# A change to a kernel

A Trainium2 kernel in Tile. Each change is traced through the code before it is run; then its result is given, and at the end why.

## The inputs

From the reference program:

~~~python
D_MODEL = 2048
BATCH = 1
SEQ = 256
DEPTH = 1
HEAD_DIM = 128
GRID_W = 64
Q_BLOCK = 128
A_Q_HEADS = 8
A_KV_HEADS = 2
A_GROUP = A_Q_HEADS // A_KV_HEADS
B_HEADS = 8
WIN_ROWS_MAX = 8
WIN_COLS = 16
A_WIDTH = A_Q_HEADS * HEAD_DIM
B_WIDTH = B_HEADS * HEAD_DIM
MIX_WIDTH = A_WIDTH + B_WIDTH
A_KV_WIDTH = A_KV_HEADS * HEAD_DIM
IN_WIDTH = A_WIDTH + 2 * A_KV_WIDTH + 3 * B_WIDTH
D_FF = 4 * D_MODEL
PLE_DIM = 256
ROPE_THETA = 10000.0
ROPE_AXIS_DIM = HEAD_DIM // 2
NORM_EPS = 1e-6
CTX_LEN = 256
D_CONV = D_MODEL // 2
CONV_WIDTH = 31
CONV_PAD = (CONV_WIDTH - 1) // 2
D_HGRN = D_MODEL // 2
HGRN_HEAD_DIM = 128
HGRN_HEADS = D_HGRN // HGRN_HEAD_DIM
HGRN_CHUNK = 64
D_FF_2 = 4 * D_MODEL
N_MOD = 6
EPS = 1e-6
D_IN = 5 * D_HGRN + 2 * D_CONV + 2 * D_MODEL
_drawn_inputs = setup_inputs
def setup_inputs(seed=0):
    out = dict(first_inputs(seed))
    for name, value in second_inputs(seed + 1).items():
        if name != "x":
            out[name + "_2"] = value
    return out
def setup_inputs(seed=0):
    import zlib
    import numpy as np
    out = dict(_drawn_inputs(seed))
    spreads = {}
    factors = {'q_norm': 3.73,
     'k_norm': 3.203,
     'pre_ple_norm': 5.635,
     'ctx_2': 8.0,
     'c_ctx_2': 8.0,
     'b_mod_2': 3.637,
     'norm_pre_mix_2': 5.952,
     'norm_post_mix_2': 7.9,
     'norm_pre_mlp_2': 6.643,
     'norm_post_mlp_2': 7.849,
     'conv_dw_b_2': 64.0,
     'conv_ln_g_2': 64.0,
     'conv_ln_b_2': 200.0,
     'hgrn_lb_logits_2': 8.0,
     'hgrn_norm_g_2': 8.0}
    for name, (base, spread) in spreads.items():
        noise = np.random.default_rng([zlib.crc32(name.encode()), seed]).standard_normal(out[name].shape)
        drawn = base * np.exp(spread * noise) if base else spread * noise
        out[name] = __import__('jax').numpy.asarray(drawn.astype(out[name].dtype))
    for name, factor in factors.items():
        out[name] = (out[name] * factor).astype(out[name].dtype)
    return out
~~~

## The kernel

This version passes the check below. Parts that the changes do not touch are left out, as marked.

~~~python
import math
from collections import deque
from contextlib import ExitStack
import numpy as np
import concourse.bacc as bacc
import concourse.bass as bass
import concourse.tile as tile
from concourse import bass_utils, mybir
from concourse._compat import with_exitstack
F32 = mybir.dt.float32
F32R = mybir.dt.float32r
U8 = mybir.dt.uint8
AF = mybir.ActivationFunctionType
ALU = mybir.AluOpType
AX = mybir.AxisListType
P = 128
T = 256
D = 2048
KT = D // P
FF = 8192
NB = 512
HD = 128
EPS = 1e-6
SCALE = 1.0 / math.sqrt(HD)
NEG = -1.0e30
GRID_W = 64
CONV_W = 31
LOOK_DMA = 6
LOOK_SPLIT = 2
CREDIT = 1.5
VEC_OPS = 2
COLS = {}
def _col_layout():
    off = 0
    for name, n in (
        ("pre_mix_norm", 16), ("pre_mlp_norm", 16), ("pre_ple_norm", 16),
        ("norm_pre_mix_2", 16), ("norm_pre_mlp_2", 16), ("norm_post_mix_2", 16), ("norm_post_mlp_2", 16), ("c_2", 16), ("c_ctx_2", 16),
        ("b_mod_2", 96), ("conv_dw_b_2", 8), ("conv_ln_g_2", 8), ("conv_ln_b_2", 8),
        ("hgrn_norm_g_2", 8), ("hgrn_lb_logits_2", 32), ("conv_dw_w_2", 8 * CONV_W),
    ):
        COLS[name] = (off, n)
        off += n
    return off
NCOLS = _col_layout()
class Lhs:
    def __init__(self):
        self.parts, self.ready = {}, set()
    def put(self, k0, hi, lo):
        for i in range(hi.shape[1]):
            self.parts[k0 + i] = (hi[:, i], lo[:, i])
    def __getitem__(self, kt):
        return self.parts[kt]
class Unit:
    def __init__(self, mode, w, lhs, evac=None, kts=None, first=True, last=True, ps=None, pre=None):
        self.mode, self.w, self.lhs, self.evac = mode, w, lhs, evac
        self.kts = list(kts) if kts is not None else list(range(w.shape[0] // P))
        self.first, self.last, self.pre = first, last, pre
        self.ps = ps if ps is not None else {}
@with_exitstack
def tile_two_blocks(ctx: ExitStack, tc: tile.TileContext, a: dict):
    nc = tc.nc
    PS = bass.MemoryType.PSUM
    pool = lambda n, b, **kw: ctx.enter_context(tc.tile_pool(name=n, bufs=b, **kw))
    cp = pool("cp", 1)
    big = pool("big", 7)
    mid = pool("mid", 2)
    tmp = pool("tmp", 4)
    t2p = pool("t2p", 4)
    stp = pool("stp", 16)
    drp = pool("drp", 1, space=bass.MemoryType.DRAM)
    vap = pool("vap", 1)
    rawp = pool("rawp", 5)
    hip = pool("hip", 3)
    lop = pool("lop", 3)
    accp = pool("accp", 2, space=PS)
    msp = pool("msp", 4, space=PS)
    ctx.enter_context(tc.manual_schedule())
    act, dve, pool_e, pe = nc.scalar, nc.vector, nc.gpsimd, nc.tensor
    cnt = [0]
    x1_scratch = drp.tile([T, D], F32, name="x1_scratch")
    def nm(s):
        cnt[0] += 1
        return f"{s}_{cnt[0]}"
    def slot(dt=F32):
        return big.tile([P, 4096], dt, tag="big", name=nm("big"))
    def slot8(dt=F32):
        return mid.tile([P, 2048], dt, tag="mid", name=nm("mid"))
    def t4(dt=F32):
        return tmp.tile([P, 1024], dt, tag="tmp", name=nm("tmp"))
    def t2():
        return t2p.tile([P, 512], F32, tag="t2", name=nm("t2"))
    def st(n):
        return stp.tile([P, 16], F32, tag="st", name=nm("st"))[:, 0:n]
    def bank():
        return msp.tile([P, 512], F32, tag="ms", name=nm("ms"))
    def lhs16(lhs):
        h, l = slot(F32R), slot(F32R)
        lhs.put(0, h.rearrange("p (k t) -> p k t", t=T), l.rearrange("p (k t) -> p k t", t=T))
        return lhs
    def lhs_pair(lhs, k0, t):
        s = t.rearrange("p (a k t) -> p a k t", a=2, t=T)
        lhs.put(k0, s[:, 0], s[:, 1])
        return s[:, 0], s[:, 1]
    def stt(out, in0, scalar, in1, op0=ALU.mult, op1=ALU.add):
        dve.scalar_tensor_tensor(out, in0, scalar, in1, op0=op0, op1=op1)
    def tt(out, in0, in1, op):
        dve.tensor_tensor(out=out, in0=in0, in1=in1, op=op)
    def ts(out, in0, s1, s2=None, op0=ALU.mult, op1=None):
        if op1 is None:
            dve.tensor_scalar(out, in0, s1, None, op0=op0)
        else:
            dve.tensor_scalar(out, in0, s1, s2, op0=op0, op1=op1)
    def actf(out, in_, func, **kw):
        act.activation(out=out, in_=in_, func=func, **kw)
    def f32(ap):
        return ap.bitcast(F32)
    cols = cp.tile([P, NCOLS], F32, name="cols")
    ident = cp.tile([P, P], F32, name="ident")
    ones = cp.tile([P, P], F32, name="ones")
    hmask = cp.tile([P, 14, 64], U8, name="hmask")
    nhalf = cp.tile([P, 1], F32, name="nhalf")
    modc = cp.tile([P, 128], F32, name="modc")
    silc = cp.tile([P, 32], F32, name="silc")
    lbt = cp.tile([P, 32], F32, name="lbt")
    sblk = cp.tile([P, 64], F32, name="sblk")
    def col(name, i=None):
        o, n = COLS[name]
        return cols[:, o:o + n] if i is None else cols[:, o + i:o + i + 1]
    lanes = {"a": deque(), "b": deque(), "c": deque()}
    credit = [0.0]
    def run_lane(k):
        q = lanes[k]
        if not q:
            return False
        try:
            credit[0] -= next(q[0]) or 0.0
        except StopIteration:
            q.popleft()
            return run_lane(k)
        return True
    def tick():
        credit[0] = min(credit[0] + CREDIT, 1.5)
        run_lane("a")
        for _ in range(VEC_OPS if len(vops) < 12 else 4):
            if vops:
                vops.popleft()()
        for k in ("c", "b"):
            if credit[0] > 0:
                run_lane(k)
    def flush(ks="acb"):
        while any(run_lane(k) for k in ks):
            pass
    def need(lhs, kt):
        while kt not in lhs.ready:
            assert any(run_lane(k) for k in "acb"), "operand never made"
    def rms_pow(out, ss, n):
        tmpv = st(out.shape[1])
        ts(tmpv, ss, 1.0 / n, EPS, ALU.mult, ALU.add)
        pool_e.tensor_tensor(out=out, in0=tmpv, in1=nhalf.to_broadcast([P, out.shape[1]]), op=ALU.pow)
    def split_into(lhs, kt, src):
        hi, lo = lhs[kt]
        actf(hi, src, AF.Copy)
        tt(lo, src, f32(hi), ALU.subtract)
    def tr_block(src, b, lhs, s1, b1=None):
        for pr in range(2):
            pb = bank().rearrange("p (j t) -> p j t", j=2)
            for j in range(2):
                kt = 4 * b + 2 * pr + j
                for h in range(2):
                    pe.transpose(pb[:, j, h * P:(h + 1) * P], src[:, h, kt * P:(kt + 1) * P], ident)
            for j in range(2):
                kt = 4 * b + 2 * pr + j
                hi, lo = lhs[kt]
                if b1 is None:
                    actf(hi, pb[:, j], AF.Copy, scale=s1[:, kt:kt + 1])
                    stt(lo, pb[:, j], s1[:, kt:kt + 1], f32(hi), ALU.mult, ALU.subtract)
                else:
                    actf(hi, pb[:, j], AF.Identity, scale=s1[:, kt:kt + 1], bias=b1[:, kt:kt + 1])
                    y = t2()[:, 0:T]
                    ts(y, pb[:, j], s1[:, kt:kt + 1], b1[:, kt:kt + 1], ALU.mult, ALU.add)
                    tt(lo, y, f32(hi), ALU.subtract)
                lhs.ready.add(kt)
    subs = []
    def add(u):
        for i in range(0, len(u.kts), 2):
            subs.append((u, i, min(2, len(u.kts) - i)))
    raws, his, los = {}, {}, {}
    def emit_dma(i):
        u, k0, n = subs[i]
        raw = rawp.tile([P, 2, NB], F32, tag="raw", name=nm("raw"))
        r0 = u.kts[k0] * P
        nc.sync.dma_start(out=raw[:, 0:n], in_=u.w[r0:r0 + n * P, :].rearrange("(k p) n -> p k n", p=P))
        raws[i] = raw
    def emit_split(i):
        u, k0, n = subs[i]
        raw = raws.pop(i)
        hi = hip.tile([P, 2, NB], F32R, tag="whi", name=nm("whi"))
        lo = lop.tile([P, 2, NB], F32R, tag="wlo", name=nm("wlo"))
        actf(hi[:, 0:n], raw[:, 0:n], AF.Copy)
        tt(lo[:, 0:n], raw[:, 0:n], f32(hi[:, 0:n]), ALU.subtract)
        his[i], los[i] = hi, lo
    def emit_vec(i):
        u, k0, n = subs[i]
        u.evac(u, raws.pop(i), k0, n)
    def emit_mm(i):
        u, k0, n = subs[i]
        if k0 == 0:
            if u.pre is not None:
                u.pre()
            if u.first:
                u.ps["t"] = accp.tile([P, 1024], F32, tag="acc", name=nm("acc"))
        ps = u.ps["t"]
        hi, lo = his.pop(i), los.pop(i)
        for j in range(n):
            kt = u.kts[k0 + j]
            need(u.lhs, kt)
            xh, xl = u.lhs[kt]
            first = u.first and k0 + j == 0
            last = u.last and k0 + j == len(u.kts) - 1
            if u.mode == "nat":
                for h in range(2):
                    o = ps[:, h * NB:(h + 1) * NB]
                    sl = slice(h * P, (h + 1) * P)
                    pe.matmul(o, lhsT=xh[:, sl], rhs=hi[:, j], start=first, stop=False)
                    pe.matmul(o, lhsT=xh[:, sl], rhs=lo[:, j], start=False, stop=False)
                    pe.matmul(o, lhsT=xl[:, sl], rhs=hi[:, j], start=False, stop=last)
            else:
                for b in range(4):
                    o = ps[:, b * T:(b + 1) * T]
                    sl = slice(b * P, (b + 1) * P)
                    pe.matmul(o, lhsT=hi[:, j, sl], rhs=xh, start=first and b % 2 == 0, stop=False)
                    pe.matmul(o, lhsT=hi[:, j, sl], rhs=xl, start=False, stop=False)
                    pe.matmul(o, lhsT=lo[:, j, sl], rhs=xh, start=False, stop=last and b % 2 == 1)
        if k0 + n == len(u.kts) and u.evac is not None:
            u.evac(ps)
    h = slot().rearrange("p (s d) -> p s d", s=2)
    xin = a["x"][0].rearrange("(s p) d -> p s d", p=P)
    nc.scalar.dma_start(out=cols, in_=a["cols"])
    nc.scalar.dma_start(out=ident, in_=a["ident"])
    for b in range(4):
        nc.sync.dma_start(out=h[:, :, b * NB:(b + 1) * NB], in_=xin[:, :, b * NB:(b + 1) * NB])
    dve.memset(ones, 1.0)
    dve.memset(nhalf, -0.5)
    lhs_in = lhs16(Lhs())
    def rowtile(dst, src, n):
        pool_e.dma_start(out=dst, in_=src.rearrange("(o n) -> o n", o=1).to_broadcast([P, n]))
    rstd0 = cp.tile([P, 2], F32, name="rstd0")
    rstd1 = cp.tile([P, 2], F32, name="rstd1")
    att = slot()
    qaT = att[:, 0:2048].rearrange("p (h t) -> p h t", h=8)
    kaT = att[:, 2048:2560].rearrange("p (h t) -> p h t", h=2)
    va = att[:, 2560:3072].rearrange("p (s c) -> p s c", s=2)
    tabs = att[:, 3072:4096].rearrange("p (k s d) -> p k s d", k=4, s=2)
    def start_task():
        ss = st(8)
        for b in range(4):
            tr_block(h, b, lhs_in, col("pre_mix_norm"))
            for s in range(2):
                actf(t2(), h[:, s, b * NB:(b + 1) * NB], AF.Square, accum_out=ss[:, s * 4 + b:s * 4 + b + 1])
            yield 0.0
        s2 = st(2)
        dve.tensor_reduce(out=s2, in_=ss.rearrange("p (s b) -> p s b", s=2), axis=AX.X, op=ALU.add)
        rms_pow(rstd0, s2, D)
        yield 0.0
    def prep_task():
        lg = col("hgrn_lb_logits_2").rearrange("p (d l h) -> p d l h", d=2, l=2)
        mx, e0, e1 = st(16), st(16), st(16)
        v = lambda x: x.rearrange("p (d h) -> p d h", d=2)
        tt(v(mx), lg[:, :, 0], lg[:, :, 1], ALU.max)
        tt(v(e0), lg[:, :, 0], v(mx), ALU.subtract)
        tt(v(e1), lg[:, :, 1], v(mx), ALU.subtract)
        actf(e0, e0, AF.Exp)
# ... lines 273 to 293 left out
    def ev_scaled(dst, ps, rstd):
        for s in range(2):
            actf(dst[:, s], ps[:, s * NB:(s + 1) * NB], AF.Copy, scale=rstd[:, s:s + 1])
# ... lines 297 to 321 left out
    def tr_heads(nat, c0, nh, dstT):
        for p0 in range(0, nh, 2):
            pb = bank().rearrange("p (j t) -> p j t", j=2)
            for j in range(2):
                for s in range(2):
                    c = c0 + (p0 + j) * HD
                    pe.transpose(pb[:, j, s * P:(s + 1) * P], nat[:, s, c:c + HD], ident)
            actf(dstT[:, p0:p0 + 2], pb, AF.Copy)
            yield 0.0
# ... lines 331 to 354 left out
                for s in range(2):
                    pe.matmul(pb[:, s], lhsT=qT[:, s * P:(s + 1) * P], rhs=kT, start=True, stop=True)
                w = t2().rearrange("p (s k) -> p s k", s=2)
                src, sc = pb, SCALE
                if bias is not None:
                    row = lambda z: z.rearrange("p s (r c) -> p (s r) c", c=GRID_W)
                    stt(row(w), row(pb), SCALE, row(bias)[:, :, ::-1], ALU.mult, ALU.add)
                    src, sc = w, 1.0
                mx, sm = st(2), st(2)
                dve.tensor_reduce(out=mx, in_=src, axis=AX.X, op=ALU.max)
                ts(mx, mx, -sc)
                for s in range(2):
                    actf(w[:, s], src[:, s], AF.Exp, scale=sc, bias=mx[:, s:s + 1], accum_out=sm[:, s:s + 1])
                dve.reciprocal(out=sm, in_=sm)
                for s in range(2):
                    ts(w[:, s], w[:, s], sm[:, s:s + 1])
                pt[i] = w
            yield 1.5 if bias is None else 2.1
    nats = {}
    def ev_qa(u):
        def f(ps):
            nat = t4().rearrange("p (s c) -> p s c", s=2)
            ev_scaled(nat, ps, rstd0)
            lanes["b"].append(norm_rope_task(nat, 0, 4, 0, qaT[:, 4 * u:4 * u + 4]))
        return f
    def ev_kva(ps):
        nat = t4().rearrange("p (s c) -> p s c", s=2)
        ev_scaled(nat, ps, rstd0)
        dve.tensor_copy(va, nat[:, :, 256:512])
        lanes["b"].append(norm_rope_task(nat, 0, 2, 2, kaT))
        lanes["b"].append(heads_task([(i, qaT[:, i], kaT[:, i // 4], va[:, :, (i // 4) * HD:(i // 4 + 1) * HD], None)
                                      for i in range(8)]))
    grp = {}
    def ev_b(g, which):
        def f(ps):
            if which == 0:
                s = slot()
                grp[g] = dict(q=s[:, 0:1024].rearrange("p (h t) -> p h t", h=4),
                              k=s[:, 1024:2048].rearrange("p (h t) -> p h t", h=4),
                              v=s[:, 2048:3072].rearrange("p (s c) -> p s c", s=2),
                              m=s[:, 3072:3584].rearrange("p (s k) -> p s k", s=2))
                b8 = slot8()
                grp[g]["b"] = b8.rearrange("p (h s k) -> p h s k", h=4, s=2)
                t = a["bias_flip"]
                bv = b8.rearrange("p (h s r c) -> p h s r c", h=4, s=2, r=4)
                for hh in range(4):
                    for s in range(2):
                        for rl in range(2):
                            src = bass.AP(t.tensor, t.offset + (4 * g + hh) * 465 + (7 - 2 * s - rl) * 31 + 15 - 63,
                                          [[1, 64], [31, 4], [1, 64]])
                            pool_e.dma_start(out=bv[rl * 64:rl * 64 + 64, hh, s], in_=src)
                pool_e.dma_start(out=grp[g]["m"], in_=a["wmask"])
            gd = grp[g]
            if which == 2:
                ev_scaled(gd["v"], ps, rstd0)
                for hh in range(4):
                    tt(gd["b"][:, hh], gd["b"][:, hh], gd["m"], ALU.add)
                lanes["b"].append(heads_task([(8 + 4 * g + i, gd["q"][:, i], gd["k"][:, i],
                                               gd["v"][:, :, i * HD:(i + 1) * HD], gd["b"][:, i]) for i in range(4)]))
                return
            nat = t4().rearrange("p (s c) -> p s c", s=2)
            ev_scaled(nat, ps, rstd0)
            lanes["b"].append(tr_heads(nat, 0, 4, gd["q" if which == 0 else "k"]))
        return f
    w_in = a["w_in"][0]
    nsl = lambda w, c0: w[:, c0:c0 + NB]
    add(Unit("nat", nsl(w_in, 0), lhs_in, ev_qa(0)))
    add(Unit("nat", nsl(w_in, 512), lhs_in, ev_qa(1)))
    add(Unit("nat", nsl(w_in, 1024), lhs_in, ev_kva))
    for g in range(2):
        for which in range(3):
            add(Unit("nat", nsl(w_in, 1536 + 1024 * which + 512 * g), lhs_in, ev_b(g, which)))
    w_o = a["w_o"][0]
    S = {}
    def new_mix():
        S["mix"] = slot().rearrange("p (s d) -> p s d", s=2)
        S["ss"] = st(8)
    def ev_mix(nb, after=None):
        def f(ps):
            if nb == 0:
                new_mix()
            pv = ps.rearrange("p (s c) -> p s c", s=2)
            for s in range(2):
                actf(t2(), pv[:, s], AF.Square, accum_out=S["ss"][:, s * 4 + nb:s * 4 + nb + 1])
            tt(S["mix"][:, :, nb * NB:(nb + 1) * NB], pv, gain(nb), ALU.mult)
            if nb == 3:
                after()
        return f
    def resid_rs():
        s2, rs = st(2), st(2)
        dve.tensor_reduce(out=s2, in_=S["ss"].rearrange("p (s b) -> p s b", s=2), axis=AX.X, op=ALU.add)
        rms_pow(rs, s2, D)
        return rs
    def upd(dst, mix, rs, b):
        for s in range(2):
            sl = slice(b * NB, (b + 1) * NB)
            stt(dst[:, s, sl], mix[:, s, sl], rs[:, s:s + 1], h[:, s, sl], ALU.mult, ALU.add)
    def resid_task(rs, lhs, gcol, rstd_out):
        mix = S["mix"]
        upd(h, mix, rs, 0)
        upd(h, mix, rs, 1)
        for b in range(4):
            tr_block(h, b, lhs, gcol)
            if b < 2:
                upd(h, mix, rs, b + 2)
            yield 0.0
        ss = st(2)
        for s in range(2):
            actf(mix[:, s], h[:, s], AF.Square, accum_out=ss[:, s:s + 1])
        rms_pow(rstd_out, ss, D)
        yield 0.0
    def load_row(src, nb):
        t = t2()
        rowtile(t, src[nb * NB:(nb + 1) * NB], NB)
        S["gain", nb] = t
    def gain(nb):
        return S.pop(("gain", nb)).rearrange("p (o c) -> p o c", o=1).to_broadcast([P, 2, NB])
    def after_wo():
        rs = resid_rs()
        lhs16(u_lhs)
        lanes["a"].append(resid_task(rs, u_lhs, col("pre_mlp_norm"), rstd1))
    u_lhs = Lhs()
    psA, psB = {}, {}
    row_o = lambda nb: (lambda: load_row(a["post_mix_norm"][0], nb))
    add(Unit("nat", nsl(w_o, 0), mixT, None, kts=range(0, 12), last=False, ps=psA))
    add(Unit("nat", nsl(w_o, 512), mixT, None, kts=range(0, 12), last=False, ps=psB, pre=row_o(0)))
    add(Unit("nat", nsl(w_o, 0), mixT, ev_mix(0), kts=range(12, 16), first=False, ps=psA, pre=row_o(1)))
    add(Unit("nat", nsl(w_o, 512), mixT, ev_mix(1), kts=range(12, 16), first=False, ps=psB))
    add(Unit("nat", nsl(w_o, 1024), mixT, ev_mix(2), pre=row_o(2)))
    add(Unit("nat", nsl(w_o, 1536), mixT, ev_mix(3, after_wo), pre=row_o(3)))
    def mlp(w_up, w_dn, lhs, pre0, pre_last, evac_last):
        chunks = {}
        dl = [Lhs() for _ in range(4)]
        def ev_up(c, u):
            def f(ps):
                if u == 0:
                    chunks[c] = lhs_pair(dl[c // 2], 8 * (c % 2), slot(F32R))
                hi, lo = (z[:, 4 * u:4 * u + 4] for z in chunks[c])
                r = t4()
                actf(r, ps, AF.Relu)
                actf(r, r, AF.Square)
                rv = r.rearrange("p (k t) -> p k t", t=T)
                actf(hi, rv, AF.Copy)
                tt(lo, rv, f32(hi), ALU.subtract)
                k0 = 8 * (c % 2) + 4 * u
                dl[c // 2].ready.update(range(k0, k0 + 4))
            return f
        def ev_dn(d, nb):
            def f(ps):
                if d == 0 and nb == 0:
                    new_mix()
                pv = ps.rearrange("p (s c) -> p s c", s=2)
                dst = S["mix"][:, :, nb * NB:(nb + 1) * NB]
                if d == 0:
                    actf(dst, pv, AF.Copy)
                else:
                    tt(dst, dst, pv, ALU.add)
                if d == 3:
                    evac_last(nb, dst)
            return f
        def up(c):
            return [Unit("T", nsl(w_up, c * 1024 + u * NB), lhs, ev_up(c, u), pre=pre0 if c == 0 and u == 0 else None)
                    for u in range(2)]
        def down(d):
            wd = w_dn[d * 2048:(d + 1) * 2048, :]
            return [Unit("nat", nsl(wd, nb * NB), dl[d], ev_dn(d, nb), pre=pre_last(nb) if d == 3 else None)
                    for nb in range(4)]
        units = up(0) + up(1) + up(2) + down(0) + up(3) + up(4) + down(1) + up(5) + up(6) + down(2) + up(7) + down(3)
        return units
    def mlp_last(nb, dst, after):
        for s in range(2):
            actf(t2(), dst[:, s], AF.Square, accum_out=S["ss"][:, s * 4 + nb:s * 4 + nb + 1])
        tt(dst, dst, gain(nb), ALU.mult)
        if nb == 3:
            after()
    vec_units = []
    vops = deque()
    def ev_vec(blk, with_ctx, st_):
        def f(u, raw, k0, n):
            def op(j, kt, c):
                def g():
                    if kt == 0 and c == 0:
                        st_["acc"] = vap.tile([P, 1024], F32, tag="vacc", name=nm("vacc")).rearrange(
                            "p (c n) -> p c n", c=2)
                    acc = st_["acc"][:, c]
                    sc = silc[:, c * 16 + kt:c * 16 + kt + 1]
                    if kt == 0:
                        ts(acc, raw[:, j], sc)
                    else:
                        stt(acc, raw[:, j], sc, acc, ALU.mult, ALU.add)
                    if kt == 15 and c == int(with_ctx):
                        lanes["a"].append(finish_vec(blk, with_ctx, st_["acc"]))
                return g
            for j in range(n):
                for c in range(2 if with_ctx else 1):
                    vops.append(op(j, u.kts[k0 + j], c))
        return f
    def finish_vec(blk, with_ctx, acc):
        sec, nb = blk // 4, blk % 4
        o = COLS["b_mod_2"][0] + blk * 4
        yield 0.0
        pb = bank()
        for c in range(2 if with_ctx else 1):
            for j in range(4):
                pe.matmul(pb[:, c * 4 + j:c * 4 + j + 1], lhsT=acc[:, c, j * P:(j + 1) * P], rhs=ones[:, 0:1],
                          start=True, stop=True)
        yield 0.0
        for c in range(2 if with_ctx else 1):
            dst = {0: 0, 1: 16, 2: 96, 3: 64, 4: 80, 5: 112}[sec] + (32 if c else 0) + nb * 4
            tt(modc[:, dst:dst + 4], pb[:, c * 4:c * 4 + 4], cols[:, o:o + 4], ALU.add)
            if sec in (2, 5):
                g = col("norm_post_mix_2" if sec == 2 else "norm_post_mlp_2")[:, nb * 4:nb * 4 + 4]
                tt(modc[:, dst:dst + 4], modc[:, dst:dst + 4], g, ALU.mult)
    def gate_row_task(c0, nb):
        dg = t2()
        for j in range(4):
            ts(dg[:, j * P:(j + 1) * P], ident, modc[:, c0 + nb * 4 + j:c0 + nb * 4 + j + 1])
        S["gain", nb] = t2()
        yield 0.5
        yield 0.0
        pb = bank()
        for j in range(4):
            pe.matmul(pb[:, j * P:(j + 1) * P], lhsT=ones, rhs=dg[:, j * P:(j + 1) * P], start=True, stop=True)
        actf(S["gain", nb], pb, AF.Copy)
        yield 0.0
    w_mod = a["w_mod_2"][0]
    vec_subs = {}
    for blk in range(24):
        u = Unit("vec", nsl(w_mod, blk * NB), None, None)
        u.evac = ev_vec(blk, blk < 8, {})
        vec_subs[blk] = [(u, i, 2) for i in range(0, 16, 2)]
    vec_all = [x for blk in [*range(8), *range(12, 20), *range(8, 12), *range(20, 24)] for x in vec_subs[blk]]
    def add_mixed(units, every, n=None):
        n = len(vec_all) if n is None else n
        vecs = [vec_all.pop(0) for _ in range(min(n, len(vec_all)))]
        add_list(units, vecs, every)
    def add_list(units, vecs, every):
        k = 0
        for u in units:
            for i in range(0, len(u.kts), 2):
                subs.append((u, i, min(2, len(u.kts) - i)))
                k += 1
                if vecs and k >= every:
                    k -= every
                    subs.append(vecs.pop(0))
        subs.extend(vecs)
    def silu_c():
        cc = cols[:, COLS["c_2"][0]:COLS["c_2"][0] + 32]
        actf(silc, cc, AF.Sigmoid)
        tt(silc, silc, cc, ALU.mult)
    rstd2 = cp.tile([P, 2], F32, name="rstd2")
    def after_mlp1():
        r1sq, rr, s2 = st(2), st(2), st(2)
        tt(r1sq, rstd1, rstd1, ALU.mult)
        dve.tensor_reduce(out=s2, in_=S["ss"].rearrange("p (s b) -> p s b", s=2), axis=AX.X, op=ALU.add)
        tt(s2, s2, r1sq, ALU.mult)
        tt(s2, s2, r1sq, ALU.mult)
        rms_pow(rr, s2, D)
        tt(rr, rr, r1sq, ALU.mult)
        lhs16(g_lhs)
        lanes["a"].append(resid_task(rr, g_lhs, col("pre_ple_norm"), rstd2))
    def before_ple(nb):
        def f():
            load_row(a["post_mlp_norm"][0], nb)
            if nb == 0:
                lanes["a"].append(p_task())
        return f
    def before_gate(nb):
        def f():
            load_row(a["post_ple_norm"][0], nb)
            if nb == 0:
                lanes["b"].append(ctx_task())
        return f
    g_lhs = Lhs()
    mlp1 = mlp(a["w_up"][0], a["w_down"][0], u_lhs, silu_c,
               before_ple,
               lambda nb, dst: mlp_last(nb, dst, after_mlp1))
    add_mixed(mlp1, 2.6, 96)
    p_lhs = Lhs()
    E = {}
    def p_task():
        pn = t2().rearrange("p (s c) -> p s c", s=2)
        pool_e.dma_start(out=pn, in_=a["p"][0, 0].rearrange("(s p) c -> p s c", p=P))
        yield 0.0
        pl = t4(F32R).rearrange("p (a k t) -> p a k t", a=2, k=2)
        p_lhs.put(0, pl[:, 0], pl[:, 1])
        pb = bank().rearrange("p (k t) -> p k t", k=2)
        for k in range(2):
            for s in range(2):
                pe.transpose(pb[:, k, s * P:(s + 1) * P], pn[:, s, k * P:(k + 1) * P], ident)
            split_into(p_lhs, k, pb[:, k])
        p_lhs.ready.update((0, 1))
        yield 0.7
    def ev_proj(nb):
        def f(ps):
            if nb == 0:
                E["e"] = slot().rearrange("p (s d) -> p s d", s=2)
            actf(E["e"][:, :, nb * NB:(nb + 1) * NB], ps.rearrange("p (s c) -> p s c", s=2), AF.Copy)
        return f
    def ev_gate(nb):
        def f(ps):
            if nb == 0:
                S["mix"] = E["e"]
                S["ss"] = st(8)
            sg = t4().rearrange("p (s c) -> p s c", s=2)
            for s in range(2):
                actf(sg[:, s], ps[:, s * NB:(s + 1) * NB], AF.Sigmoid, scale=rstd2[:, s:s + 1])
            dst = S["mix"][:, :, nb * NB:(nb + 1) * NB]
            tt(dst, dst, sg, ALU.mult)
            mlp_last(nb, dst, after_gate)
        return f
    w_proj = a["w_ple_proj"][0]
    add_proj = [Unit("nat", nsl(w_proj, nb * NB), p_lhs, ev_proj(nb)) for nb in range(4)]
    for u in add_proj:
        add(u)
    w_gate = a["w_ple_gate"][0]
    for nb in range(4):
        add(Unit("nat", nsl(w_gate, nb * NB), g_lhs, ev_gate(nb),
                 pre=before_gate(nb)))
    x_lhs = Lhs()
    c_lhs = Lhs()
    s_m, s_c, s_f = sblk[:, 0:16], sblk[:, 16:32], sblk[:, 32:48]
    def mk_scale(dst, sc0, gname):
        stt(dst, modc[:, sc0:sc0 + 16], 1.0, col(gname), ALU.add, ALU.mult)
    def norm_mod_task(src, xn, lhs, s1, b1):
        ss, rs = st(8), st(2)
        for b in range(4):
            for s in range(2):
                sl = slice(b * NB, (b + 1) * NB)
                actf(t2(), src[:, s, sl], AF.Square, accum_out=ss[:, s * 4 + b:s * 4 + b + 1])
        s2 = st(2)
        dve.tensor_reduce(out=s2, in_=ss.rearrange("p (s b) -> p s b", s=2), axis=AX.X, op=ALU.add)
        rms_pow(rs, s2, D)
        yield 0.2
        for b in range(4):
            sl = slice(b * NB, (b + 1) * NB)
            for s in range(2):
                ts(xn[:, s, sl], src[:, s, sl], rs[:, s:s + 1])
            if b == 0:
                yield 0.7
        for b in range(4):
            tr_block(xn, b, lhs, s1, b1)
            yield 2.6
    def ctx_task():
        cn = slot().rearrange("p (s d) -> p s d", s=2)
        pool_e.dma_start(out=cn, in_=a["ctx_2"][0].rearrange("(s p) d -> p s d", p=P))
        mk_scale(s_m, 16, "norm_pre_mix_2")
        mk_scale(s_c, 48, "norm_pre_mix_2")
        for _ in range(8):
            yield 0.0
        lhs16(c_lhs)
        yield from norm_mod_task(cn, cn, c_lhs, s_c, modc[:, 32:48])
    w2 = a["w_in_2"][0]
    S0 = {}
    C = {}
    def lb_col(d, hd):
        return lbt[:, d * 8 + hd:d * 8 + hd + 1], lbt[:, 16 + d * 8 + hd:16 + d * 8 + hd + 1]
    def forget(f, ps, d, g):
        actf(f, ps, AF.Sigmoid)
        for i in range(4):
            lb, omlb = lb_col(d, 4 * g + i)
            fi = f[:, i * T:(i + 1) * T]
            ts(fi, fi, omlb, lb, ALU.mult, ALU.add)
    def ctx_state_task(g, d, f):
        f3 = f.rearrange("p (h t) -> p h t", t=T)
        pr = t4()
        p3 = pr.rearrange("p (h t) -> p h t", t=T)
        z = t2()[:, 0:T]
        dve.memset(z, 0.0)
        for i in range(4):
            fi, pi = (f3[:, i, ::-1], p3[:, i, ::-1]) if d == 0 else (f3[:, i], p3[:, i])
            dve.tensor_tensor_scan(out=pi, data0=fi, data1=z, initial=1.0, op0=ALU.mult, op1=ALU.add)
            yield 0.6
        ts(f, f, -1.0, 1.0, ALU.mult, ALU.add)
        if d == 0:
            tt(f3[:, :, 0:T - 1], f3[:, :, 0:T - 1], p3[:, :, 1:T], ALU.mult)
        else:
            tt(f3[:, :, 1:T], f3[:, :, 1:T], p3[:, :, 0:T - 1], ALU.mult)
        yield 1.7
        kT = t4().rearrange("p (s c) -> p s c", s=2)
        for s in range(2):
            pb = bank()
            for i in range(4):
                pe.transpose(pb[:, i * P:(i + 1) * P], f3[:, i, s * P:(s + 1) * P], ident)
            actf(kT[:, s], pb, AF.Copy)
        yield 0.0
        pb = bank()
        v = C[g]
        for i in range(4):
            c = slice(i * P, (i + 1) * P)
            for s in range(2):
                pe.matmul(pb[:, c], lhsT=kT[:, s, c], rhs=v[:, s, c], start=s == 0, stop=s == 1)
        if "t" not in S0:
            S0["t"] = slot8().rearrange("p (d h c) -> p d h c", d=2, h=8)
        actf(S0["t"][:, d, 4 * g:4 * g + 4], pb.rearrange("p (h c) -> p h c", h=4), AF.Copy)
        yield 0.0
    def ev_ctx(g, which):
        def f(ps):
            if which == 0:
                C[g] = t4().rearrange("p (s c) -> p s c", s=2)
                actf(C[g], ps.rearrange("p (s c) -> p s c", s=2), AF.Copy)
                return
            ft = t4()
            forget(ft, ps, which - 1, g)
            lanes["b"].append(ctx_state_task(g, which - 1, ft))
        return f
    ctx_units = [Unit("nat" if k == 0 else "T", nsl(w2, 1024 * k + NB * g), c_lhs, ev_ctx(g, k))
                 for g in range(2) for k in range(3)]
    def x_in_task(rs):
        mix = S["mix"]
        for b in range(4):
            upd(h, mix, rs, b)
        lhs16(x_lhs)
        yield from norm_mod_task(h, mix, x_lhs, s_m, modc[:, 0:16])
        nc.scalar.dma_start(out=x1_scratch.rearrange("(s p) d -> p s d", p=P), in_=h)
        yield 0.0
    def after_gate():
        lanes["a"].append(x_in_task(resid_rs()))
# ... lines 773 to 775 left out
    V = {}
    def cwt(b, j):
        o = COLS["conv_dw_w_2"][0] + b * CONV_W + j
        return cols[:, o:o + 1]
    def ev_cg(g):
        def f(ps):
            V["sig"] = t4()
            actf(V["sig"], ps, AF.Sigmoid)
        return f
# ... lines 785 to 812 left out
    def conv_v_task():
        co, uv = V["co"], V["uv"]
        for b in range(4):
            o, u = co[:, 4 + b], uv[:, b]
            ts(o, u, cwt(4 + b, 15), col("conv_dw_b_2", 4 + b), ALU.mult, ALU.add)
            for dr in (1, -1, 2, -2, 3, -3):
                n = (4 - abs(dr)) * 64
                o0, i0 = (0, dr * 64) if dr > 0 else (-dr * 64, 0)
                stt(o[:, o0:o0 + n], u[:, i0:i0 + n], cwt(4 + b, 15 + dr), o[:, o0:o0 + n], ALU.mult, ALU.add)
            yield 1.6
        yield from conv_ln_task()
# ... lines 824 to 869 left out
    R = {}
# ... lines 871 to 891 left out
    def hgrn_task(g):
# ... lines 893 to 900 left out
        on = [xx_.rearrange("p (h c) -> p h c", h=4) for xx_ in (sw[:, 3072:3584], sw[:, 3584:4096])]
# ... lines 902 to 925 left out
        while m < 128:
            nb_ = 64 // m
            pss = []
            for d in range(2):
                pb = bank()
                pbv = pb.rearrange("p (s h t) -> p s h t", s=2, h=4)
                K_, Q_ = (Kf, Qf) if d == 0 else (Kb, Qb)
# ... lines 933 to 962 left out
        for d in range(2):
            pb = bank().rearrange("p (h t) -> p h t", h=4)
            K_, Q_ = (Kf, Qf) if d == 0 else (Kb, Qb)
# ... lines 966 to 1009 left out
    def hg_units(g):
        return [Unit("nat" if k in "ig" else "T", nsl(w2, col0[k] + NB * g), x_lhs, ev_hg(g, k)) for k in "ifbgq"]
    def conv_units(g):
        return [Unit("T", nsl(w2, 6144 + NB * g), x_lhs, ev_cg(g)), Unit("T", nsl(w2, 5120 + NB * g), x_lhs, ev_cv(g))]
    b2 += conv_units(0) + conv_units(1) + hg_units(0) + hg_units(1)
    y_T = Lhs()
    M = {}
    def ev_sig(ps):
        M["sig"] = t4()
        actf(M["sig"], ps, AF.Sigmoid)
    def ev_pw(nb):
        def f(ps):
            if nb == 0:
                M["y"] = slot().rearrange("p (n c) -> p n c", n=4)
            tt(M["y"][:, nb], M["sig"], ps, ALU.mult)
        return f
    def ev_ho(nb):
        def f(ps):
            if nb == 0:
                M["T"] = [slot(F32R).rearrange("p (k t) -> p k t", t=T) for _ in range(2)]
                y_T.put(0, *M["T"])
            y = M["y"][:, nb]
            tt(M["sig"], M["sig"], ps, ALU.mult)
            tt(y, y, M["sig"], ALU.add)
            yv = y.rearrange("p (k t) -> p k t", t=T)
            hi, lo = (z[:, 4 * nb:4 * nb + 4] for z in M["T"])
            actf(hi, yv, AF.Copy)
            tt(lo, yv, f32(hi), ALU.subtract)
            y_T.ready.update(range(4 * nb, 4 * nb + 4))
# ... lines 1039 to 1046 left out
    def after_wout():
        lanes["a"].append(x1_task(resid_rs()))
    def x1_task(rs):
        mix = S["mix"]
        hv = H["h"]
        for b in range(4):
            for s in range(2):
                sl = slice(b * NB, (b + 1) * NB)
                stt(hv[:, s, sl], mix[:, s, sl], rs[:, s:s + 1], hv[:, s, sl], ALU.mult, ALU.add)
        mk_scale(s_f, 80, "norm_pre_mlp_2")
        lhs16(m_lhs)
        yield from norm_mod_task(hv, mix, m_lhs, s_f, modc[:, 64:80])
    H = {}
    def reload_h():
        H["h"] = slot().rearrange("p (s d) -> p s d", s=2)
        pool_e.dma_start(out=H["h"], in_=x1_scratch.rearrange("(s p) d -> p s d", p=P))
    w_out = a["w_out_2"][0]
    def pre_out(nb):
        def f():
            lanes["a"].append(gate_row_task(96, nb))
            if nb == 0:
                reload_h()
        return f
# ... lines 1070 to 1074 left out
    def after_mlp2():
        rs = resid_rs()
        mix, hv = S["mix"], H["h"]
        ov = a["out"][0].rearrange("(s p) d -> p s d", p=P)
        for b in range(4):
            sl = slice(b * NB, (b + 1) * NB)
            for s in range(2):
                stt(mix[:, s, sl], mix[:, s, sl], rs[:, s:s + 1], hv[:, s, sl], ALU.mult, ALU.add)
            (nc.sync if b % 2 == 0 else nc.scalar).dma_start(out=ov[:, :, sl], in_=mix[:, :, sl])
# ... lines 1084 to 1089 left out
    for i, sub in enumerate(subs):
        while loaded < min(i + LOOK_DMA, len(subs)):
            emit_dma(loaded)
            loaded += 1
# ... lines 1094 to 1132 left out
_DIRECT = (
# ... lines 1134 to 1154 left out
def build(nc, arrs):
    aps = {}
    for n, v in arrs.items():
        aps[n] = nc.dram_tensor(n, v.shape, mybir.dt.from_np(v.dtype), kind="ExternalInput").ap()
    aps["out"] = nc.dram_tensor("out", (1, T, D), F32, kind="ExternalOutput").ap()
    with tile.TileContext(nc) as tc:
        tile_two_blocks(tc, aps)
def kernel(**inputs):
    arrs = _layout(inputs)
    nc = bacc.Bacc("TRN2", target_bir_lowering=False, num_devices=1)
    build(nc, arrs)
    res = bass_utils.run_bass_kernel_spmd(nc, [arrs], core_ids=[0])
    return res.results[0]["out"]
~~~

## The check

Each version is built for the chip and then run in the instruction-level simulator with its race detector on. The run must end, and the outputs must be finite and agree with the reference within bounds. A version can fail by a data race, a semaphore race, a deadlock, NaN or inf, wrong values, a read of memory that it has not written, or a refusal by the build. The simulator fills memory that was never written with NaN and refuses most reads of bytes that still belong to an earlier tile. Tile gives a tile its slot at its first write; tiles of one tag take their slots in the order in which the code first writes them, while other ready work may be reordered; a deadlock over slots is found when the kernel is built.

## Change 1, to the kernel above

~~~diff
--- before.py
+++ after.py
@@ -552,7 +552,8 @@
     def finish_vec(blk, with_ctx, acc):
         sec, nb = blk // 4, blk % 4
         o = COLS["b_mod_2"][0] + blk * 4
-        yield 0.0
+        for _ in range(3):
+            yield 0.0
         pb = bank()
         for c in range(2 if with_ctx else 1):
             for j in range(4):
~~~

### Trace

1. The diff has one hunk, in `finish_vec`: one `yield 0.0` before `pb = bank()` becomes three. No shape or index changes. What moves is the emission point of the matmuls that read `acc` (pool `vap`, tag `vacc`, `bufs` 1), of the `ms` bank they write, and of the `tt` writes into `modc`.

2. Resumptions per task. `run_lane` makes one `next` on the head of its queue. Before: call 1 reaches the first yield, call 2 emits the matmuls, call 3 emits the `modc` writes. After: calls 1 to 3 only yield, call 4 emits the matmuls, call 5 the writes. `tick` runs lane "a" once, before that tick's vector operations. If the last operation of a block pops in tick t, the task is appended in t, and its matmuls come in tick t+4 instead of t+2, unless `need` or `flush` adds calls.

3. Are the bank and `modc` harmed by the delay? The bank is taken after the new yields, so it is not held longer: it still spans one yield. `modc` readers such as `gate_row_task` are appended to the same FIFO lane "a", behind finishes already queued. `ctx_task` reads columns 16 and 48, made by blocks 4 to 7, whose vector subs are among the first 64 of the 96 mixed into `mlp1`. `mlp1` has 32 units of 8 subs, 256 in all, and 96 × 2.6 = 249.6, so they end inside it. Those reads remain far behind; this part closes.

4. Does the lane back up? A block has 8 vector subs, with about 2.6 matrix subs for each, so over 20 ticks if each sub ticks once. Five calls fit, so finishes do not accumulate. FIFO order holds.

5. Who writes `vacc` next? `if kt == 0 and c == 0:` makes a new tile, and `ts(acc, raw[:, j], sc)` is its first write. With `vap = pool("vap", 1)` there is one slot, so that write must wait for the preceding block's accessors, the `pe.matmul(... lhsT=acc[:, c, ...])` lines of `finish_vec` included.

6. How many ticks separate two blocks? In `add_list` with `every` 2.6, k goes 3 → 0.4, 3.4 → 0.8, 2.8 → 0.2, 3.2 → 0.6, 2.6 → 0. Gaps repeat 3, 3, 2, 3, 2. After vector sub 8 the gap is 3, after 16 it is 3, after 24 it is 2, after 32 it is 2. In blocks 0 to 7 `with_ctx` is true, so a sub queues four operations; at `VEC_OPS` 2 they pop in ticks s and s+1, so t = s+1.

7. The main loop's tick placement is left out. If every sub ticks once, vector subs included, the next block starts at s+4 = t+3 for gap 3 and s+3 = t+2 for gap 2. The old matmuls at t+2 are emitted ahead of both, since lane "a" precedes the vector operations; the gap of 2 fits exactly. The new matmuls at t+4 come after both: the first write of the next `vacc` tile is emitted one or two ticks ahead of the last readers of the old one.

8. Can the readers still run ahead on the tensor engine? The write waits on Vector. The Trainium skill states that the Vector queue is strict FIFO and that matmuls start and complete in program order. Between write and finish matmuls lie one or two ticks of matrix work, which needs `lo` from `tt(lo[:, 0:n], ...)` on the same Vector engine. `LOOK_SPLIT = 2` puts some splits ahead, but with a two-tick shift a split emitted behind the blocked write is likely to be required first. The cycle is then: write waits for finish matmuls, these wait behind an `emit_mm`, which waits for its split, which waits behind the write. `tc.manual_schedule()` suggests that the code's order is kept.

9. Could it become stale data instead? The new tile is a separate tile with tracked accessors, so overwriting before the matmuls read is excluded by the slot wait. No race or wrong value follows from the delay.

10. Weighing: `modc`, the bank and lane order close. The open fault is the single `vacc` slot, whose next first write now precedes the old readers at early block boundaries, certainly by block 3 to 4 under one tick per sub. More ticks per sub, or free reordering, would save it. The forecast is a slot deadlock found at build.

Verdict before the run: it deadlocks (chance of passing: 32 in 100).

### Result

The version deadlocked.

~~~text
DeadlockException: Deadlock detected!
Tile vacc_866_5387 (needed by I-5388, InstTensorScalarPtr from kernel.py::110) is waiting for a slot of tag 'vacc' of pool 'vap' (bufs=1); all of that tag's slots are held by vacc_794_4879.
Tile raw_872_5428 (needed by I-5429, InstDMACopy from kernel.py::192) is waiting for a slot of tag 'raw' of pool 'rawp' (bufs=5); all of that tag's slots are held by raw_849_5227, raw_859_5323, raw_862_5355, raw_863_5357, raw_867_5390.
If the tiles on a line above must be live at the same time, raise bufs= for their tag or give some of them another tag.
  line 1166, in kernel: build(nc, arrs)
  line 1161, in build: with tile.TileContext(nc) as tc:
~~~

## Trying a fix

Steps 7 and 8 found it: `vacc_866_5387`, a block's first `ts` write, precedes the matmuls that read `vacc_794_4879`, the holder under bufs=1. `raw_872_5428`, with five holders under bufs=5, is stuck too. A repair can emit those matmuls before that write.

~~~diff
--- before.py
+++ after.py
@@ -530,4 +530,5 @@
     vec_units = []
     vops = deque()
+    vpend = set()
     def ev_vec(blk, with_ctx, st_):
         def f(u, raw, k0, n):
@@ -535,4 +536,6 @@
                 def g():
                     if kt == 0 and c == 0:
+                        while vpend:
+                            assert run_lane("a"), "vector block never finished"
                         st_["acc"] = vap.tile([P, 1024], F32, tag="vacc", name=nm("vacc")).rearrange(
                             "p (c n) -> p c n", c=2)
@@ -544,4 +547,5 @@
                         stt(acc, raw[:, j], sc, acc, ALU.mult, ALU.add)
                     if kt == 15 and c == int(with_ctx):
+                        vpend.add(blk)
                         lanes["a"].append(finish_vec(blk, with_ctx, st_["acc"]))
                 return g
@@ -560,4 +564,5 @@
                 pe.matmul(pb[:, c * 4 + j:c * 4 + j + 1], lhsT=acc[:, c, j * P:(j + 1) * P], rhs=ones[:, 0:1],
                           start=True, stop=True)
+        vpend.discard(blk)
         yield 0.0
         for c in range(2 if with_ctx else 1):
~~~

The next block's first operation now drives lane "a" until the old block's matmuls are emitted, so `vacc` readers always precede its next writer. The three yields stay, and no SBUF is added; a second `vacc` slot would cost 4 KiB per partition in a nearly full memory. The risk is that forced calls advance another lane "a" task early, or that the longer finishes delay a gate row. Both affect few calls, so a pass is likely. Chance of passing: 86 in 100.

The patched version passed the check.

The patched version passed, which bears out the order of `vacc` writer and readers; it was not run on a chip. The patch cures the fault and keeps the three yields, but forced lane "a" calls give back part of the added delay when a next block starts early. How often they fire was not shown, nor was the forecast's risk to gate rows. The patch leaves `rawp` at five slots, so the reported wait for a `raw` slot went away with the `vacc` inversion.

## Why change 1 failed

`vap = pool("vap", 1)` leaves one accumulator slot, and Tile frees it for the next tile only after the last use of the old one, here the matmuls of `finish_vec`. Before the change they came after one yield, on the second call of the task. That count of calls, set against the spacing of the subs, was part of the protection; no printed line enforced it.

On a chip. The build stops while the instructions are being ordered, so no program exists and nothing reaches a chip.

The trace in hindsight. The forecast was right. Steps 7 and 8 together decided it, with the slot wait of step 5.

Step 6 is false at "2.6 → 0" and "after 24 it is 2": 2.6 is stored slightly high, so after four subtractions k lies just below 0.6, and two more subs leave it just short of 2.6. The gaps begin 3, 3, 2, 3, 3, and after vector sub 24 the gap is 3; after 32 it is 2. The outcome stands.

Step 7 rested on left-out main-loop lines, as it said. Step 8's "suggests that the code's order is kept" was a guess; the runs confirm that this version deadlocks and that emitting the matmuls before the write passes, not that a split closes the cycle.

To carry over. When a change delays the last readers of a tile under manual scheduling, count in emission order whether the first write of the tile that needs its slot now precedes them; in a one-slot pool that is the very next tile of the tag. Check also whether the blocked engine feeds those readers.
